# A change to a kernel

A Trainium2 kernel in Tile for eight cores. Each change is traced through the code before it is run; then its result is given, and at the end why.

## The inputs

From the reference program:

~~~python
D_MODEL = 1024
BATCH = 1
SEQ = 1024
DEPTH = 2
MEM_LEN = 256
N_BRANCH = 4
BRANCH_W = 512
BLOCK_Q = 128
A_GROUPS = 4
A_CHUNK = 128
A_GW = BRANCH_W // A_GROUPS
B_HEADS = 8
B_KV = 2
B_GQ = B_HEADS // B_KV
B_HD = 64
CMP_LEN = 32
CMP_STRIDE = 16
SEL_LEN = 64
SEL_N = 8
WIN = 256
C_HEADS = 8
C_HD = 64
M_HEADS = 4
M_HD = BRANCH_W // M_HEADS
ROPE_THETA = 10000.0
EPS = 1e-6
NEG = -1e30
BIG = 1e9
IN_SIZES = (
    BRANCH_W, BRANCH_W, BRANCH_W,
    B_HEADS * B_HD, B_KV * B_HD, B_KV * B_HD, B_KV * B_HD,
    B_KV * B_HD, B_KV * B_HD, B_KV * B_HD, B_HEADS * 3, BRANCH_W,
    C_HEADS * C_HD, C_HEADS * C_HD, C_HEADS * C_HD, C_HEADS, BRANCH_W,
    M_HEADS * M_HD, BRANCH_W,
)
D_IN = int(sum(IN_SIZES))
IN_SPLITS = tuple(int(c) for c in np.cumsum(IN_SIZES)[:-1])
kernel_name = 'hybrid_gmlp_nsa_fox_mem_block'
_drawn_inputs = setup_float32
def setup_float32(seed: int = 0) -> dict:
    key = jax.random.key(0)
    k = jax.random.split(key, 21)
    f32 = jnp.float32
    nrm = lambda kk, shape, sc: jax.random.normal(kk, shape, f32) * sc
    L, D = DEPTH, D_MODEL
    return {
        'x': nrm(k[0], (BATCH, SEQ, D), 1.0),
        'mem': nrm(k[1], (BATCH, MEM_LEN, D), 1.0),
        'w_in': nrm(k[2], (L, D, D_IN), D ** -0.5),
        'g_pre': 1.0 + nrm(k[3], (L, D), 0.02),
        'g_post': 1.0 + nrm(k[4], (L, D), 0.02),
        'g_mem': 1.0 + nrm(k[5], (L, D), 0.02),
        'w_mem_kv': nrm(k[6], (L, D, 2 * BRANCH_W), D ** -0.5),
        'a_ln_g': 1.0 + nrm(k[7], (L, BRANCH_W), 0.02),
        'a_ln_b': nrm(k[8], (L, BRANCH_W), 0.02),
        'a_ws': nrm(k[9], (L, A_GROUPS, A_CHUNK, A_CHUNK), A_CHUNK ** -0.5),
        'a_bs': 1.0 + nrm(k[10], (L, A_GROUPS, A_CHUNK), 0.1),
        'b_cmp_pos_k': nrm(k[11], (L, CMP_LEN, B_HD), 0.02),
        'b_cmp_w1_k': nrm(k[12], (L, CMP_LEN * B_HD, B_HD), (CMP_LEN * B_HD) ** -0.5),
        'b_cmp_w2_k': nrm(k[13], (L, B_HD, B_HD), B_HD ** -0.5),
        'b_cmp_pos_v': nrm(k[14], (L, CMP_LEN, B_HD), 0.02),
        'b_cmp_w1_v': nrm(k[15], (L, CMP_LEN * B_HD, B_HD), (CMP_LEN * B_HD) ** -0.5),
        'b_cmp_w2_v': nrm(k[16], (L, B_HD, B_HD), B_HD ** -0.5),
        'c_fbias': 2.0 + nrm(k[17], (L, C_HEADS), 0.5),
        'w_br': nrm(k[18], (L, N_BRANCH, BRANCH_W, D), BRANCH_W ** -0.5),
        'w_gate': nrm(k[19], (L, D, N_BRANCH, D), D ** -0.5),
        'w_o': nrm(k[20], (L, D, D), D ** -0.5),
    }
def setup_float32(seed=0):
    import zlib
    import numpy as np
    out = dict(_drawn_inputs(seed))
    spreads = {}
    factors = {'g_mem': 8.0,
     'a_ln_g': 30.481,
     'a_ln_b': 32.847,
     'b_cmp_pos_k': 64.0,
     'b_cmp_pos_v': 42.43,
     'a_bs': 4.124,
     'b_cmp_w1_k': 6.227,
     'b_cmp_w2_k': 6.236,
     'c_fbias': 3.513}
    for name, (base, spread) in spreads.items():
        noise = np.random.default_rng([zlib.crc32(name.encode()), seed]).standard_normal(out[name].shape)
        drawn = base * np.exp(spread * noise) if base else spread * noise
        out[name] = jnp.asarray(drawn.astype(out[name].dtype))
    for name, factor in factors.items():
        out[name] = (out[name] * factor).astype(out[name].dtype)
    return out
def setup_inputs():
    return {k: jnp.asarray(v).astype(jnp.bfloat16) for k, v in setup_float32(0).items()}
~~~

## The kernel

This version passes the check below. Parts that the changes do not touch are left out, as marked.

~~~python
import numpy as np
import ml_dtypes
from concourse import mybir
import concourse.bass as bass
BF = mybir.dt.bfloat16
F32 = mybir.dt.float32
I32 = mybir.dt.int32
AF = mybir.ActivationFunctionType
ALU = mybir.AluOpType
AX = mybir.AxisListType
NEG = -1e30
BIG = 1e9
EPS = 1e-6
GROUP = [list(range(8))]
CORES = ("core_a", "core_b", "hbm")
A_U, B_Q, B_KC, B_VC, B_KS, B_VS, B_KW, B_VW, B_G, B_Z = 0, 1536, 2048, 2176, 2304, 2432, 2560, 2688, 2816, 2840
C_Q, C_K, C_V, C_F, C_Z, M_Q = 3352, 3864, 4376, 4888, 4896, 5408
def input_shard_spec():
    return {
        "x": (None, CORES, None),
        "w_mem_kv": (None, None, CORES),
        "w_br": (None, None, None, CORES),
        "w_gate": (None, None, None, CORES),
    }
def _consts():
# ... lines 26 to 29 left out
    for m in range(128):
        if m % 64 < 32:
            rot[m + 32, m] = -1.0
        else:
            rot[m - 32, m] = 1.0
    mask_qk = np.where(f > p, NEG, 0.0)
# ... lines 36 to 52 left out
        rrow[r * 128:(r + 1) * 128, 96 + (r // 4) * 4:100 + (r // 4) * 4] = 1.0
    sel = np.zeros((2, 128, 64), np.float32)
    for g in range(2):
        sel[g, g * 64:(g + 1) * 64] = np.eye(64)
    s = np.arange(1024)[None, :]
    ind = (s // 64 == np.arange(16)[:, None]).astype(np.float32)
    esel = ind
    t = 512 + np.arange(4)[None, :, None] * 128 + np.arange(128)[:, None, None]
    cur = t // 64
    blk = np.arange(16)[None, None, :]
    forced = (blk == 0) | (blk == cur) | (blk == cur - 1)
    future = blk > cur
    ia = np.where(forced | future, 0.0, 1.0).reshape(128, 64)
    ib = np.where(forced, BIG, np.where(future, NEG, 0.0)).reshape(128, 64)
    cf = np.concatenate([tri01, np.ones((128, 128)), ia, ib], 1).astype(np.float32)
    g4 = (np.arange(512)[None, :] // 128 == np.arange(4)[:, None]).astype(np.float32)
    bf = ml_dtypes.bfloat16
    return cb1.astype(bf), cb2.astype(bf), esel.astype(bf), cf, g4.astype(bf), rrow, sel.astype(bf)
def weave(*gens):
    gens = list(gens)
    while gens:
        for g in list(gens):
            try:
                next(g)
            except StopIteration:
                gens.remove(g)
def take(g, n):
    for _ in range(n):
        next(g, None)
class K:
    T2 = {"junk", "h", "mp", "mpT", "fy", "nyw", "nys", "cmp", "cmp0", "cmp1", "mg", "mgt0", "mgt1", "mgt2", "mgt3", "ybT", "ycT", "nacc", "cpT", "cpn", "ya", "ym", "azs", "mzs", "vl", "mkvmine", "mq", "wsT", "kvr", "rx", "rc", "rs", "impm", "kt1", "kvs", "ga", "gq", "ge0", "ge1", "po0", "po1", "junkf", "P", "wPr", "sPa", "fPa", "sw", "sz", "fw"}
    SAME = {"yamA": "wm", "wo1": "wa2", "gt": "wa1", "wPT": "kvA", "memw": "kvA", "sPb": "ybA", "fPb": "ycA", "mgA": "hT", "wkv": "kvA", "xa0": "ycA", "xa1": "ybA"}
    gate_on = None
    def __init__(self, tc, ins, outs, P, PS):
        self.tc, self.nc, self.ins, self.out, self.P, self.PS = tc, tc.nc, ins, outs[0], P, PS
    def sb(self, shape, dt, name, bufs=1):
        tag = self.SAME.get(name, name)
        if name in self.T2:
            tag, bufs = "t2", 13
        return self.P.tile(list(shape), dt, name=name, tag=tag, bufs=bufs)
    def mm(self, dt=F32):
        n = 512 if dt == F32 else 1024
        return self.PS.tile([128, n], dt, name="mm", tag="mm", bufs=2)
    def big(self):
        return self.PS.tile([128, 1024], F32, name="big", tag="big", bufs=2)
    def small(self, dt=F32):
        n = 512 if dt == F32 else 1024
        return self.PS.tile([128, n], dt, name="small", tag="small", bufs=2)
    def mark(self):
        return len(self.nc.cur_bb.bb.instructions)
    def span(self, a, b=None, eng=None):
        return [i for i in list(self.nc.cur_bb.bb.instructions)[a:b] if eng is None or i.engine == eng]
    def hold(self, insts, behind, sync=False):
        info = mybir.DependencyInfo(mybir.DependencyClass.NoSync, mybir.DependencyReason.DATA)
        for i in insts:
            if i.engine == behind.engine and i.name != behind.name:
                self.tc.add_manual_dep(i, behind.name, info, reason="order")
    def ttr(self, out, a, b, op):
        self.nc.vector.tensor_tensor(out, a, b, op=op)
    def rsqrt16(self, v, n, name):
        nc = self.nc
        a = self.sb([128, n], F32, name + "a", 2)
        t = self.sb([128, n], F32, name + "t", 2)
# ... lines 116 to 123 left out
    def allgather(self, dst, src):
        with self.tc.collective(replica_groups=GROUP, shared_outs=[dst], sems=1) as cc:
            cc.remote_dma_broadcast_einops(dst, src, remote_sem=cc.sems[0], repeat="R p f -> S p R f")
            cc.wait_inc(cc.sems[0], 16, acquire=[dst])
    def alltoall(self, dst, src):
        with self.tc.collective(replica_groups=GROUP, shared_outs=[dst], sems=1) as cc:
            cc.remote_dma_broadcast_einops(dst, src, remote_sem=cc.sems[0], rearrange="R p S f -> S p R f")
            cc.wait_inc(cc.sems[0], 16, acquire=[dst])
    def load(self, out, in_):
        i = self.nc.sync.dma_start(out=out, in_=in_)
        if self.gate_on is not None:
            self.tc.add_manual_dep(i.ins, self.gate_on, mybir.DependencyInfo(mybir.DependencyClass.Sync, mybir.DependencyReason.DATA), reason="load behind exchange")
        return i
    def setup(self):
        nc, ins = self.nc, self.ins
# ... lines 139 to 169 left out
        E = mybir.EngineType
        self.engines = E.PE, E.DVE, E.Activation
        self.consts = cb2, e2, cf, g4, sel
    def heat(self, n, behind=None):
        ps = self.mm()
        for j in range(n):
            i = self.nc.tensor.matmul(ps[:], lhsT=self.blank[:, 0:128], rhs=self.blank[:], start=True, stop=True).ins
            if behind is not None:
                self.hold([i], behind)
    def consts_q(self):
        c2 = self.sb([128, 1024], BF, "c2")
        self.load(c2[:], self.nc.inline_tensor(self.consts[0], name="kc2")[:, :])
        self.cos, self.sin = c2[:, 0:512], c2[:, 512:1024]
    def consts_k(self):
        nc = self.nc
        cb2, e2, cfn, g4n, seln = self.consts
        self.sel = self.sb([128, 64], BF, "sel")
        self.Kb = self.sb([128, 1024], BF, "Kb")
        self.Kw = self.sb([128, 1024], BF, "Kw")
        self.load(self.sel[:], nc.inline_tensor(seln.reshape(256, 64), name="ksel")[bass.ds(self.grp * 128, 128), :])
        self.load(self.Kb[64:80, :], nc.inline_tensor(e2, name="ke2")[:, :])
        self.Qb = self.sb([128, 1024], BF, "Qb")
        self.Qw = self.sb([128, 1024], BF, "Qw")
        self.Qc = self.sb([128, 1024], BF, "Qc")
        self.Kc = self.sb([128, 1024], BF, "Kc")
        self.V = self.sb([128, 8, 3, 64], BF, "V")
        self.Kd = self.sb([128, 1040], BF, "Kd")
        nc.gpsimd.memset(self.Kd[:, 1024:1040], 0.0)
    def consts_rest(self):
        nc = self.nc
        cb2, e2, cfn, g4n, seln = self.consts
        cf = self.sb([128, 384], F32, "cf")
        self.g4 = self.sb([4, 512], BF, "g4")
        self.load(cf[:], nc.inline_tensor(cfn, name="kcf")[:, :])
        self.load(self.g4[:], nc.inline_tensor(g4n, name="kg4")[:, :])
        self.tri, self.ones = cf[:, 0:128], cf[:, 128:256]
        self.ia, self.ib = cf[:, 256:320], cf[:, 320:384]
    def load_kv(self, l):
        W = self.ins["w_in"][l].rearrange("(p t) n -> p t n", t=8)
        self.wkv = self.sb([128, 8, 768], BF, "wkv")
        self.load(self.wkv[:], W[:, :, B_KC:B_KC + 768])
    def load_a(self, l):
        ins = self.ins
        W = ins["w_in"][l].rearrange("(p t) n -> p t n", t=8)
        self.ws = self.sb([128, 4, 128], BF, "ws")
        self.load(self.ws[:], ins["a_ws"][l].rearrange("g t s -> t g s"))
        self.bs = self.sb([4, 128], BF, "bs")
        self.load(self.bs[:], ins["a_bs"][l])
        self.ln = self.sb([128, 2, 512], BF, "ln")
        self.load(self.ln[:, 0, :], ins["a_ln_g"][l].partition_broadcast(128))
        self.load(self.ln[:, 1, :], ins["a_ln_b"][l].partition_broadcast(128))
        self.wa = [None] * 3
        for j in (1, 0, 2):
            self.wa[j] = self.sb([128, 8, 512], BF, "wa%d" % j)
            self.load(self.wa[j][:], W[:, :, j * 512:(j + 1) * 512])
    def load_m(self, l):
        W = self.ins["w_in"][l].rearrange("(p t) n -> p t n", t=8)
        self.wm = self.sb([128, 8, 1024], BF, "wm")
        for c in (0, 512):
            self.load(self.wm[:, :, c:c + 512], W[:, :, M_Q + c:M_Q + c + 512])
    def cols(self, l, dst, off, n=64):
        W = self.ins["w_in"][l].rearrange("(p t) n -> p t n", t=8)
        self.load(dst, W[:, :, bass.ds(off, n)])
    def load_q(self, l):
        self.wt = self.sb([128, 8, 192], BF, "wt")
        self.cols(l, self.wt[:, :, 128:192], B_Q + self.pid * 64)
    def load_cmp(self, l, j):
        ins = self.ins
        if j == 0:
            self.w1 = self.sb([128, 32, 64], BF, "w1")
            self.w2 = self.sb([64, 2, 64], BF, "w2")
            self.pos = self.sb([32, 128], BF, "pos")
        n = "kv"[j]
        self.load(self.w1[j * 64:(j + 1) * 64], ins["b_cmp_w1_" + n][l].rearrange("(l d) e -> d l e", l=32))
        self.load(self.w2[:, j], ins["b_cmp_w2_" + n][l])
        self.load(self.pos[:, j * 64:j * 64 + 64], ins["b_cmp_pos_" + n][l])
    def load_rows(self, l):
        pid = self.pid
        wr = self.wr = self.sb([128, 8, 196], BF, "wr")
        self.cols(l, wr[:, :, 0:64], C_V + pid * 64)
        self.cols(l, wr[:, :, 64:128], C_Z + pid * 64)
        self.cols(l, wr[:, :, 128:192], B_Z + pid * 64)
        self.cols(l, wr[:, :, 192:195], B_G + pid * 3, 3)
        self.cols(l, wr[:, :, 195:196], C_F + pid, 1)
        self.cols(l, self.wt[:, :, 0:64], C_Q + pid * 64)
        self.cols(l, self.wt[:, :, 64:128], C_K + pid * 64)
        self.fb = self.sb([128, 1], BF, "fb")
        self.load(self.fb[:], self.ins["c_fbias"][l:l + 1, bass.ds(pid, 1)].partition_broadcast(128))
    def load_g(self, l):
        ins = self.ins
        self.wg = self.sb([128, 8, 4, 128], BF, "wg")[:]
        self.load(self.wg, ins["w_gate"][l].rearrange("(p t) n e -> p t n e", t=8))
    def load_up(self, l):
        ins = self.ins
        self.wam = self.sb([128, 2, 4, 128], BF, "wam")
        for j, n in enumerate((0, 3)):
            self.load(self.wam[:, j], ins["w_br"][l, n].rearrange("(p t) e -> p t e", t=4))
        self.wbc = self.sb([128, 2, 8, 128], BF, "wbc")
        for j, n in enumerate((1, 2)):
            for h in range(2):
                self.load(self.wbc[h * 64:(h + 1) * 64, j], ins["w_br"][l, n].rearrange("(r p) e -> p r e", p=64))
        self.gp = self.sb([128, 1024], BF, "gp")
        self.load(self.gp[:], ins["g_post"][l].partition_broadcast(128))
    def load_mem(self):
        nc, ins = self.nc, self.ins
        memw = self.sb([128, 3, 2048], BF, "memw")
        mem = self.mem = memw[:, 0].rearrange("p (j d) -> p j d", j=2)
        self.load(mem, ins["mem"][0].rearrange("(j p) d -> p j d", p=128))
        wk = self.wk = memw[:, 1].rearrange("p (l t e) -> p l t e", l=2, t=8)
        self.mT = memw[:, 2].rearrange("p (t m) -> p t m", t=8)
        gm = self.sb([128, 2, 8], BF, "gm")
        for l in range(2):
            self.load(wk[:, l], ins["w_mem_kv"][l].rearrange("(p t) e -> p t e", t=8))
            self.load(gm[:, l], ins["g_mem"][l].rearrange("(p t) -> p t", t=8))
        for l in range(2):
            nc.gpsimd.tensor_tensor(wk[:, l], wk[:, l], gm[:, l].unsqueeze(2).broadcast_to([128, 8, 128]), op=ALU.mult)
    def mem_kv(self):
        nc, mem, wk = self.nc, self.mem, self.wk
        ss = self.sb([128, 2], F32, "mss")
        junk = self.sb([128, 1024], BF, "junk")
        for j in range(2):
            nc.scalar.activation(junk[:], mem[:, j, :], AF.Square, accum_out=ss[:, j:j + 1])
        nc.vector.tensor_scalar(ss[:], ss[:], 1.0 / 1024, EPS, op0=ALU.mult, op1=ALU.add)
        r = self.rsqrt16(ss[:], 2, "mr")
        for j in range(2):
            nc.vector.tensor_scalar(mem[:, j, :], mem[:, j, :], r[:, j:j + 1], 1.0 / 16, op0=ALU.mult, op1=ALU.mult)
        mT = self.mT
        yield
        for j in range(2):
            pt = self.mm(BF)
            for t in range(8):
                nc.tensor.transpose(pt[:, t * 128:(t + 1) * 128], mem[:, j].rearrange("p (d t) -> p t d", t=8)[:, t, :], self.ident)
            nc.scalar.copy(mT[:, :, j * 128:(j + 1) * 128], pt[:].rearrange("p (t m) -> p t m", t=8))
            yield
        mine = self.sb([128, 2, 256], BF, "mkvmine")
        ps = self.mm()
        for l in range(2):
            for t in range(8):
                nc.tensor.matmul(ps[:, l * 256:(l + 1) * 256], lhsT=wk[:, l, t], rhs=mT[:, t, :], start=t == 0, stop=t == 7)
        nc.scalar.copy(mine[:].rearrange("p l m -> p (l m)"), ps[:])
        self.mkv = self.sb([128, 8, 512], BF, "mkv")
        self.allgather(self.mkv[:], mine[:].rearrange("p l m -> p (l m)"))
        yield
    def load_o(self, l):
        self.wo = []
        for hf in range(2):
            wo = self.sb([128, 8, 512], BF, "wo%d" % hf)
            self.load(wo[:], self.ins["w_o"][l].rearrange("(r p) n -> p r n", p=128)[:, :, hf * 512:(hf + 1) * 512])
            self.wo.append(wo)
    def mem_v(self):
        nc = self.nc
        self.mv = []
        for l in range(2):
            mv = self.sb([128, 2, 4, 128], BF, "mv%d" % l)
            pt = self.mm(BF)
            for mb in range(2):
                for h in range(4):
                    o = (mb * 4 + h) * 128
                    nc.tensor.transpose(pt[:, o:o + 128], self.mkv[:, 4 + h, l * 256 + mb * 128: l * 256 + mb * 128 + 128], self.ident)
            nc.scalar.copy(mv[:].rearrange("p a b c -> p (a b c)"), pt[:])
            self.mv.append(mv)
    def pre(self, l):
        nc, ins = self.nc, self.ins
        gpre = self.gpre[l]
        src = self.x
        if l == 0:
            src = self.xb
            self.sxx = self.sb([128, 1], F32, "sxx")
            junk = self.sb([128, 1024], BF, "junk")
            nc.scalar.activation(junk[:], src[:], AF.Square, accum_out=self.sxx[:])
            self.rx = self.rsqrt(self.sxx, 1.0 / 1024, 1, "rx0")
        h = self.sb([128, 1024], BF, "h")
        nc.vector.tensor_scalar(h[:, 0:512], src[:, 0:512], self.rx[:], None, op0=ALU.mult)
        nc.scalar.activation(h[:, 512:1024], src[:, 512:1024], AF.Copy, scale=self.rx[:])
        if l == 0:
            self.heat(13)
        pts = [self.small(BF), self.small(BF)]
        for t in (4, 0, 5, 1, 6, 2, 7, 3):
            i = nc.tensor.transpose(pts[t // 4][:, (t % 4) * 128:(t % 4 + 1) * 128], h[:].rearrange("p (d t) -> p t d", t=8)[:, t, :], self.ident)
        self.heat(6, i.ins)
        self.hT = self.sb([128, 8, 128], BF, "hT")
        for t in range(5, 8):
            nc.scalar.activation(self.hT[:, t], pts[1][:, (t - 4) * 128:(t - 3) * 128], AF.Copy, scale=gpre[:, t:t + 1])
        self.sent = nc.vector.tensor_tensor(self.hT[:, 0:4], pts[0][:, 0:512].rearrange("p (t m) -> p t m", t=4), gpre[:, 0:4].unsqueeze(2).broadcast_to([128, 4, 128]), op=ALU.mult)
        nc.vector.tensor_scalar(self.hT[:, 4], pts[1][:, 0:128], gpre[:, 4:5], None, op0=ALU.mult)
        self.hA = self.sb([128, 8, 8, 128], BF, "hA")
        self.allgather(self.hA[:].rearrange("p r t m -> p r (t m)"), self.hT[:].rearrange("p t m -> p (t m)"))
    def warm(self, func, n=24):
        w = self.sb([128, 1], F32, "warm")
        m = self.mark()
        i = self.nc.scalar.activation(w[:], self.eps[:, 0:1], func).ins
        for b in [j for j in self.span(0, m, i.engine) if j.bass_priority is not None][-n:]:
            self.hold([i], b)
    def rsqrt(self, v, scale, eps, name):
        nc = self.nc
# ... lines 365 to 368 left out
    def branch_a(self, l):
        nc = self.nc
        gel = [None, None]
        for j in (1, 0):
            gel[j] = self.sb([128, 512], F32, "ge%d" % j)
            pu = self.mm()
            for t in range(8):
                nc.tensor.matmul(pu[:], lhsT=self.hT[:, t], rhs=self.wa[j][:, t, :], start=t == 0, stop=t == 7)
            nc.scalar.activation(gel[j][:], pu[:], AF.Gelu_apprx_tanh)
            if j == 0:
# ... lines 379 to 381 left out
        for t in range(8):
            nc.tensor.matmul(pz[:], lhsT=self.hT[:, t], rhs=self.wa[2][:, t, :], start=t == 0, stop=t == 7)
        zs = self.sb([128, 512], BF, "azs")
        nc.scalar.activation(zs[:], pz[:], AF.Tanh, scale=0.5)
        nc.vector.scalar_tensor_tensor(zs[:], zs[:], 1.0, pz[:], op0=ALU.add, op1=ALU.mult)
        wsT = self.sb([128, 4, 128], BF, "wsT")
        pt = self.mm(BF)
# ... lines 389 to 411 left out
        yield
        self.yam = self.sb([128, 8, 128], BF, "yam")
        pt = self.mm(BF)
        for t in range(4):
            nc.tensor.transpose(pt[:, t * 128:(t + 1) * 128], y[:].rearrange("p (d t) -> p t d", t=4)[:, t, :], self.ident)
        nc.scalar.copy(self.yam[:, 0:4].rearrange("p t m -> p (t m)"), pt[:, 0:512])
    def branch_m(self, l):
        nc = self.nc
        pq = self.mm()
        for h in range(4):
            for t in range(8):
                nc.tensor.matmul(pq[:, h * 128:(h + 1) * 128], lhsT=self.wm[:, t, h * 128:(h + 1) * 128], rhs=self.hT[:, t], start=t == 0, stop=t == 7)
        q = self.sb([128, 4, 128], BF, "mq")
        nc.scalar.activation(q[:].rearrange("p h m -> p (h m)"), pq[:], AF.Copy, scale=128 ** -0.5)
        pz = self.mm()
        for t in range(8):
            nc.tensor.matmul(pz[:], lhsT=self.hT[:, t], rhs=self.wm[:, t, 512:1024], start=t == 0, stop=t == 7)
        zs = self.sb([128, 512], BF, "mzs")
        nc.scalar.activation(zs[:], pz[:], AF.Tanh, scale=0.5)
# ... lines 431 to 433 left out
        den = self.sb([128, 4], F32, "mden")
        p = self.sb([128, 4, 256], BF, "mp")
        for a in range(2):
            S = self.mm()
            for h in (2 * a, 2 * a + 1):
                nc.tensor.matmul(S[:, (h % 2) * 256:(h % 2 + 1) * 256], lhsT=q[:, h], rhs=self.mkv[:, h, l * 256:(l + 1) * 256], start=True, stop=True)
            nc.vector.tensor_reduce(nm[:, 2 * a:2 * a + 2], S[:].rearrange("p (h m) -> p h m", h=2), axis=AX.X, op=ALU.max, negate=True)
            for h in (2 * a, 2 * a + 1):
                nc.scalar.activation(p[:, h], S[:, (h % 2) * 256:(h % 2 + 1) * 256], AF.Exp, bias=nm[:, h:h + 1], accum_out=den[:, h:h + 1])
            yield
        pt = self.mm(BF)
        for h in range(4):
            for b in range(2):
                o = (h * 2 + b) * 128
                nc.tensor.transpose(pt[:, o:o + 128], p[:, h, b * 128:(b + 1) * 128], self.ident)
        pT = self.sb([128, 8, 128], BF, "mpT")
        nc.vector.tensor_copy(pT[:].rearrange("p a m -> p (a m)"), pt[:])
        yield
        O = self.mm()
        for h in range(4):
            for b in range(2):
                nc.tensor.matmul(O[:, h * 128:(h + 1) * 128], lhsT=pT[:, h * 2 + b], rhs=self.mv[l][:, b, h, :], start=b == 0, stop=b == 1)
        rd = self.sb([128, 4], F32, "mrd")
        nc.vector.reciprocal(rd[:], den[:])
        y = self.sb([128, 512], BF, "ym")
        self.ttr(y[:].rearrange("p (h d) -> p h d", h=4), O[:].rearrange("p (h d) -> p h d", h=4), rd[:].unsqueeze(2).broadcast_to([128, 4, 128]), ALU.mult)
        nc.vector.scalar_tensor_tensor(y[:], y[:], 0.5, zs[:], op0=ALU.mult, op1=ALU.mult)
        yield
        pt = self.mm(BF)
        for t in range(4):
            nc.tensor.transpose(pt[:, t * 128:(t + 1) * 128], y[:].rearrange("p (d t) -> p t d", t=4)[:, t, :], self.ident)
        nc.scalar.copy(self.yam[:, 4:8].rearrange("p t m -> p (t m)"), pt[:, 0:512])
        self.yamA = self.sb([128, 8, 8, 128], BF, "yamA")
        self.allgather(self.yamA[:].rearrange("p r t m -> p r (t m)"), self.yam[:].rearrange("p t m -> p (t m)"))
    def kv_own(self, l):
        nc = self.nc
        pp = [self.mm(), self.mm()]
        for ps, c, n in ((pp[0], 0, 512), (pp[1], 512, 256)):
            for t in range(8):
                nc.tensor.matmul(ps[:, 0:n], lhsT=self.hT[:, t], rhs=self.wkv[:, t, c:c + n], start=t == 0, stop=t == 7)
        kinds = [pp[0][:, 0:256], pp[0][:, 256:512], pp[1][:, 0:256]]
        rr = self.rr
        t1 = self.sb([128, 3, 128], F32, "kt1")
        t2 = self.sb([128, 3, 128], F32, "fy")
        kr = self.sb([128, 4, 128], BF, "kvr")
        own = self.sb([128, 768], BF, "kvs")
        for k in range(3):
            src = kinds[k][:, 0:128].rearrange("p (a j) -> p a j", j=32)
            self.ttr(t1[:, k].rearrange("p (a j) -> p a j", j=32), src, rr[:, 0:32].unsqueeze(1).broadcast_to([128, 4, 32]), ALU.mult)
            for h in range(2):
                self.ttr(t2[:, k].rearrange("p (a j) -> p a j", j=32)[:, h::2, :], src[:, 1 - h::2, :],
                         rr[:, 32 + h * 32:64 + h * 32].unsqueeze(1).broadcast_to([128, 2, 32]), ALU.mult)
            self.ttr(kr[:, k], t1[:, k], t2[:, k], ALU.add)
        nc.scalar.copy(kr[:, 3], pp[0][:, 128:256])
        for j in range(2):
            nc.scalar.copy(own[:, 512 + j * 128:640 + j * 128], kinds[1 + j][:, 128:256])
        pt = self.small(BF)
        for k in range(4):
            nc.tensor.transpose(pt[:, k * 128:(k + 1) * 128], kr[:, k], self.ident)
        self.sent = nc.scalar.copy(own[:, 0:512], pt[:, 0:512])
        self.kvA = self.sb([128, 8, 768], BF, "kvA")
        self.allgather(self.kvA[:], own[:])
    def kv_take(self):
        nc, kvA = self.nc, self.kvA
        for c in range(2):
            ps = self.mm()
            for o, k in ((0, 0), (64, 3)):
                nc.tensor.matmul(ps[o:o + 64, :], lhsT=self.sel[:], rhs=kvA[:, c * 4:(c + 1) * 4, k * 128:(k + 1) * 128], start=True, stop=True)
            (nc.vector.tensor_copy if c else nc.scalar.copy)(self.Kd[:, c * 512:(c + 1) * 512], ps[:])
        ps = self.big()
        for c in range(2):
            for o, k in ((0, 1), (64, 2)):
                nc.tensor.matmul(ps[o:o + 64, c * 512:(c + 1) * 512], lhsT=self.sel[:], rhs=kvA[:, c * 4:(c + 1) * 4, k * 128:(k + 1) * 128], start=True, stop=True)
        nc.scalar.copy(self.Kb[0:64, :], ps[0:64, :])
        nc.scalar.copy(self.Kw[0:64, :], ps[64:128, :])
        for j in range(2):
            nc.gpsimd.tensor_copy(self.V[:, :, 1 + j, :], kvA[:, :, bass.ds(512 + j * 128 + self.grp * 64, 64)])
    def compress_bias(self):
        nc = self.nc
        pt = self.small(BF)
        nc.tensor.transpose(pt[:, 0:32], self.pos[:], self.ident[0:32, 0:32])
        posT = self.sb([128, 32], BF, "posT")
        nc.vector.tensor_copy(posT[:], pt[:, 0:32])
        self.cb = self.sb([64, 2], F32, "cb")
        self.cbh = self.sb([64, 2], F32, "cbh")
        pb = [self.small(), self.small()]
        for lo in range(32):
            for j in range(2):
                h = slice(j * 64, j * 64 + 64)
                nc.tensor.matmul(pb[j][0:64, 0:1], lhsT=self.w1[h, lo, :], rhs=posT[h, lo:lo + 1], start=lo == 0, stop=lo == 31)
        for j in range(2):
            nc.vector.tensor_copy(self.cb[:, j:j + 1], pb[j][0:64, 0:1])
        nc.vector.tensor_scalar(self.cbh[:], self.cb[:], 0.5, None, op0=ALU.mult)
    def compress(self, l):
        nc = self.nc
        pc = [self.small(), self.small()]
        for lo in range(32):
            for j in range(2):
                h = slice(j * 64, j * 64 + 64)
                nc.tensor.matmul(pc[j][0:64, 0:64], lhsT=self.w1[h, lo, :], rhs=self.Kd[h, lo:lo + 1009:16], start=lo == 0, stop=lo == 31)
        hh = self.sb([64, 192], BF, "chh")
        th = self.sb([64, 128], F32, "cth")
        hb = self.sb([64, 128], F32, "chb")
        for j in range(2):
            s = slice(j * 64, j * 64 + 64)
            nc.scalar.activation(th[:, s], pc[j][0:64, 0:64], AF.Tanh, scale=0.5, bias=self.cbh[:, j:j + 1])
            nc.vector.tensor_scalar(hb[:, s], pc[j][0:64, 0:64], self.cb[:, j:j + 1], None, op0=ALU.add)
        nc.vector.scalar_tensor_tensor(hh[:, 0:128], th[:], 1.0, hb[:], op0=ALU.add, op1=ALU.mult)
        nc.vector.tensor_copy(hh[:, 128:192], hh[:, 64:128])
        p2 = self.small()
        nc.tensor.matmul(p2[0:64, 0:64], lhsT=self.w2[:, 0, :], rhs=hh[:, 0:64], start=True, stop=True)
        nc.tensor.matmul(p2[:, 64:128], lhsT=hh[:, 64:192], rhs=self.w2[:, 1, :], start=True, stop=True)
        self.kcmp = self.sb([64, 64], BF, "kcmp")
        self.vcmp = self.sb([128, 64], BF, "vcmp")
        nc.scalar.activation(self.kcmp[:], p2[0:64, 0:64], AF.Copy, scale=0.5)
        nc.scalar.activation(self.vcmp[:], p2[:, 64:128], AF.Copy, scale=0.5)
    def proj_q(self):
        nc, Qb = self.nc, self.Qb
        ps = self.mm()
        for t in range(8):
            for hf in range(2):
                nc.tensor.matmul(ps[hf * 64:hf * 64 + 64, :], lhsT=self.wt[:, t, 128:192], rhs=self.hA[:, hf * 4:(hf + 1) * 4, t, :], start=t == 0, stop=t == 7)
        xb = self.sb([128, 512], BF, "rx")
        self.qcopy = nc.scalar.activation(xb[:], ps[:], AF.Copy, scale=0.125)
        pr = self.small()
        nc.tensor.matmul(pr[:], lhsT=self.rot, rhs=xb[:], start=True, stop=True)
        xc = self.sb([128, 512], BF, "rc")
        rs = self.sb([128, 512], BF, "rs")
        self.ttr(xc[:], xb[:], self.cos, ALU.mult)
        self.ttr(rs[:], pr[:], self.sin, ALU.mult)
        for hf in range(2):
            h = slice(hf * 64, hf * 64 + 64)
            self.ttr(Qb[0:64, hf * 512:(hf + 1) * 512], xc[h], rs[h], ALU.add)
            nc.gpsimd.tensor_copy(self.Qw[0:64, hf * 512:(hf + 1) * 512], Qb[0:64, hf * 512:(hf + 1) * 512])
    def proj_rows(self):
        nc, V = self.nc, self.V
        zt = self.zs = self.sb([128, 8, 128], BF, "zt")
        self.gf = self.sb([128, 8, 4], F32, "gf")
        for b in range(4):
            pr = self.mm()
            for k in range(2):
                for t in range(8):
                    nc.tensor.matmul(pr[:, k * 256:k * 256 + 196], lhsT=self.hA[:, 2 * b + k, t, :], rhs=self.wr[:, t, :], start=t == 0, stop=t == 7)
            pv = pr[:].rearrange("p (k n) -> p k n", k=2)
            s2 = slice(2 * b, 2 * b + 2)
            nc.scalar.copy(V[:, s2, 0, :], pv[:, :, 0:64])
            nc.vector.tensor_copy(self.gf[:, s2, :], pv[:, :, 192:196])
            nc.scalar.activation(zt[:, s2, :], pv[:, :, 64:192], AF.Tanh, scale=0.5)
            nc.vector.scalar_tensor_tensor(zt[:, s2, :], zt[:, s2, :], 1.0, pv[:, :, 64:192], op0=ALU.add, op1=ALU.mult)
            yield
    def proj_c(self):
        nc = self.nc
        for hf in range(2):
            ps = self.mm()
            s = slice(hf * 512, (hf + 1) * 512)
            for t in range(8):
                nc.tensor.matmul(ps[:], lhsT=self.wt[:, t, 0:128], rhs=self.hA[:, hf * 4:(hf + 1) * 4, t, :], start=t == 0, stop=t == 7)
            nc.scalar.activation(self.Qc[0:64, s], ps[0:64, :], AF.Copy, scale=0.125)
            nc.scalar.copy(self.Kc[0:64, s], ps[64:128, :])
    def split(self, dst_hi, dst_lo, src, tmp, mul=1.0):
        nc = self.nc
        nc.vector.tensor_copy(dst_hi, src)
        self.ttr(tmp, src, dst_hi, ALU.subtract)
        nc.vector.tensor_copy(dst_lo, tmp)
    def scatter_rows(self, dst, X, blocks, n, copy):
        nc = self.nc
        w = blocks[-1] - blocks[0] + 1
        ps = self.big()
        for b in blocks:
            nc.tensor.matmul(ps[64:64 + n, b * 128:(b + 1) * 128], lhsT=X[:, b, 0:n], rhs=self.ident, start=True, stop=True)
        lo, hi = blocks[0] * 128, (blocks[-1] + 1) * 128
        copy(dst[64:64 + n, lo:hi], ps[64:64 + n, lo:hi])
    def attend(self, Q, Kt, rows, vi, name):
        nc = self.nc
# ... lines 608 to 611 left out
        def at(i):
            o = i * (i + 1) // 2
            return (pa, o) if i < 3 else (pb, o - 6)
        def turn(i, p):
            pt = self.small(BF)
# ... lines 617 to 620 left out
            if i % 2:
                nc.scalar.copy(d, pt[:, 0:(i + 1) * 128])
            else:
                nc.vector.tensor_copy(d, pt[:, 0:(i + 1) * 128])
        last = None
        for i in range(8):
            S = self.big()
# ... lines 628 to 640 left out
        O = self.small()
# ... lines 642 to 658 left out
    def fox_decay2(self):
# ... lines 660 to 671 left out
        X = self.sb([128, 8, 3], BF, "fX")
# ... lines 673 to 677 left out
        nc.vector.tensor_copy(X[:, :, 2], t1[:])
        self.scatter_rows(Kc, X, list(range(8)), 3, nc.scalar.copy)
        nc.gpsimd.memset(Qc[64:67, :], 1.0)
    def fox(self):
        nc = self.nc
        O, den = yield from self.attend(self.Qc, self.Kc, 67, 0, "f")
        rd = self.sb([128, 8], F32, "frd")
        nc.vector.reciprocal(rd[:], den[:])
        w = self.sb([128, 8, 64], F32, "fw")
        nc.vector.scalar_tensor_tensor(w[:], self.zs[:, :, 0:64], 0.5, rd[:].unsqueeze(2).broadcast_to([128, 8, 64]), op0=ALU.mult, op1=ALU.mult)
        yc = self.sb([128, 4, 2, 64], BF, "yc")
        Ov = O[:].rearrange("p (b d) -> p b d", d=64)
        for a in range(2):
            b4 = slice(a * 4, a * 4 + 4)
            self.ttr(yc[:, :, a, :], Ov[:, b4], w[:, b4], ALU.mult)
        self.ycA = self.sb([128, 8, 512], BF, "ycA")
        self.send_heads(yc, self.ycA, "ycT")
    def cmp_half(self, a):
        nc, Qb = self.nc, self.Qb
        S = self.small()
# ... lines 698 to 713 left out
    def nsa_scores(self):
        nc = self.nc
        p, r = self.cmp_half(1)
        self.ttr(p[:], p[:], r, ALU.mult)
        ib = self.sb([128, 4, 16], F32, "impb")
        nc.vector.tensor_reduce(ib[:], p[:].rearrange("p n (j k) -> p n j k", k=4), axis=AX.X, op=ALU.add)
        self.scored = nc.vector.tensor_tensor(ib[:, :, 1:16], ib[:, :, 1:16], p[:, :, 3:63:4], op=ALU.add)
        self.impA = self.sb([128, 8, 64], F32, "impA")
        self.allgather(self.impA[:], ib[:].rearrange("p n j -> p (n j)"))
        pn = self.pn = self.sb([128, 8, 64], BF, "cpn")
        nc.scalar.copy(pn[:, 4:8], p[:])
    def nsa_early(self):
        p, r = self.cmp_half(0)
        self.ttr(self.pn[:, 0:4], p[:], r, ALU.mult)
    def nsa_pick(self):
# ... lines 729 to 742 left out
        X = self.sb([128, 8, 16], BF, "nX")
# ... lines 744 to 748 left out
    def nsa_sel(self):
        nc = self.nc
        O, den = yield from self.attend(self.Qb, self.Kb, 80, 1, "s")
        rd = self.sb([128, 8], F32, "srd")
        nc.vector.reciprocal(rd[:], den[:])
        self.ttr(rd[:], rd[:], self.g[:, :, 1], ALU.mult)
        w = self.sb([128, 8, 64], F32, "sw")
        z = self.zs[:, :, 64:128]
        self.ttr(w[:], z, rd[:].unsqueeze(2).broadcast_to([128, 8, 64]), ALU.mult)
        self.ttr(self.acc[:], self.acc[:], z, ALU.mult)
        y = self.sb([128, 8, 64], F32, "sz")
        self.ttr(y[:], O[:].rearrange("p (b d) -> p b d", d=64), w[:], ALU.mult)
        yb = self.sb([128, 4, 2, 64], BF, "yb")
        for a in range(2):
            b4 = slice(a * 4, a * 4 + 4)
            self.ttr(yb[:, :, a, :], self.acc[:, b4], y[:, b4], ALU.add)
        self.ybA = self.sb([128, 8, 512], BF, "ybA")
        self.send_heads(yb, self.ybA, "ybT")
    def nsa_win(self):
        nc, Qw = self.nc, self.Qw
        mx = self.sb([128, 8], F32, "nmw")
        den = self.wden = self.sb([128, 8], F32, "wden")
        wPT = self.wPT = self.sb([128, 8, 3, 128], BF, "wPT")
        def turn(b, p):
            pt = self.small(BF)
            m = []
            for k in range(2):
                i = 2 * b + k
                for j in range(min(i, 2) + 1):
                    nc.tensor.transpose(pt[:, (k * 3 + j) * 128:(k * 3 + j + 1) * 128], p[:, k, j * 128:(j + 1) * 128], self.ident)
            pv = pt[:, 0:768].rearrange("p (k j m) -> p k j m", k=2, j=3)
            if b:
                nc.vector.tensor_copy(wPT[:, 2 * b:2 * b + 2], pv)
            else:
                nc.scalar.copy(wPT[:, 0, 0], pv[:, 0, 0])
                nc.scalar.copy(wPT[:, 1, 0:2], pv[:, 1, 0:2])
        last = None
        for b in range(4):
            W = self.big()
            p = self.sb([128, 2, 384], BF, "wPr")
            for k in range(2):
                i = 2 * b + k
                lo = max(0, i - 2)
                n = (i - lo + 1) * 128
                o = k * 512
                nc.tensor.matmul(W[:, o:o + n], lhsT=Qw[0:64, i * 128:(i + 1) * 128], rhs=self.Kw[0:64, lo * 128:(i + 1) * 128], start=True, stop=False)
                if i >= 2:
                    nc.tensor.matmul(W[:, o:o + 128], lhsT=self.ident, rhs=self.win_qk, start=False, stop=False)
                nc.tensor.matmul(W[:, o + n - 128:o + n], lhsT=self.ident, rhs=self.mask_qk, start=False, stop=True)
                if b == 0:
                    nc.vector.tensor_reduce(mx[:, i:i + 1], W[:, o:o + n], axis=AX.X, op=ALU.max, negate=True)
            if b > 0:
                nc.vector.tensor_reduce(mx[:, 2 * b:2 * b + 2], W[:].rearrange("p (k n) -> p k n", k=2)[:, :, 0:384], axis=AX.X, op=ALU.max, negate=True)
            for k in range(2):
                i = 2 * b + k
                n = (min(i, 2) + 1) * 128
                nc.scalar.activation(p[:, k, 0:n], W[:, k * 512:k * 512 + n], AF.Exp, bias=mx[:, i:i + 1], accum_out=den[:, i:i + 1])
            if last:
                turn(*last)
            last = (b, p)
            yield
        turn(*last)
    def nsa_cmp_win(self):
# ... lines 812 to 815 left out
        pt = self.small(BF)
# ... lines 817 to 828 left out
        O = self.small()
        for i in range(8):
            lo = max(0, i - 2)
            for j in range(lo, i + 1):
                nc.tensor.matmul(O[:, i * 64:(i + 1) * 64], lhsT=self.wPT[:, i, j - lo], rhs=self.V[:, j, 2, :], start=j == lo, stop=j == i)
        rd = self.sb([128, 8], F32, "wrd")
        nc.vector.reciprocal(rd[:], self.wden[:])
# ... lines 836 to 841 left out
        pt = self.small(BF)
# ... lines 843 to 847 left out
    def gates(self):
        nc = self.nc
        self.gt = self.sb([128, 4, 1024], BF, "gt")
        for n in (0, 3, 1, 2):
            for hf in range(2):
                ps = self.mm()
                for t in range(8):
                    nc.tensor.matmul(ps[:], lhsT=self.wg[:, t, n, :], rhs=self.hA[:, hf * 4:(hf + 1) * 4, t, :], start=t == 0, stop=t == 7)
                nc.scalar.activation(self.gt[:, n, hf * 512:(hf + 1) * 512], ps[:], AF.Tanh, scale=0.5)
                yield
    def merge(self):
        nc = self.nc
        mg = self.sb([128, 1024], BF, "mg")
        tt = [self.sb([128, 1024], BF, "mgt%d" % n) for n in range(4)]
        def gated(n, s, ps):
            nc.vector.scalar_tensor_tensor(tt[n][:, s], self.gt[:, n, s], 1.0, ps[:], op0=ALU.add, op1=ALU.mult)
        H = [slice(0, 512), slice(512, 1024)]
        for j, n in enumerate((0, 3)):
            for hf in range(2):
                ps = self.mm()
                for t in range(4):
                    nc.tensor.matmul(ps[:], lhsT=self.wam[:, j, t, :], rhs=self.yamA[:, hf * 4:(hf + 1) * 4, j * 4 + t, :], start=t == 0, stop=t == 3)
                gated(n, H[hf], ps)
        self.ttr(tt[0][:], tt[0][:], tt[3][:], ALU.add)
        for j, A in ((0, self.ybA), (1, self.ycA)):
            pp = [self.mm(), self.mm()]
            for r in range(8):
                for hf in range(2):
                    h = slice(hf * 64, hf * 64 + 64)
                    i = nc.tensor.matmul(pp[hf][:], lhsT=self.wbc[h, j, r, :], rhs=A[h, r, :], start=r == 0, stop=r == 7)
            for hf in range(2):
                gated(j + 1, H[hf], pp[hf])
                d = mg if j == 1 else tt[0]
                self.ttr(d[:, H[hf]], tt[0][:, H[hf]], tt[j + 1][:, H[hf]], ALU.add)
        self.heat(16, i.ins)
        self.mgA = self.sb([128, 8, 128], BF, "mgA")
        self.alltoall(self.mgA[:], mg[:].rearrange("p (s m) -> p s m", s=8))
    def post(self, l):
        nc = self.nc
        ss = self.sb([128, 2], F32, "oss")
        so = self.sb([128, 2], F32, "oso")
        sx = self.sb([128, 2], F32, "osx")
        self.warm(AF.Sqrt)
        po = []
        late = []
        for hf in range(2):
            ps = self.mm()
            s = slice(hf * 512, (hf + 1) * 512)
            for r in range(8):
                last = nc.tensor.matmul(ps[:], lhsT=self.mgA[:, r, :], rhs=self.wo[hf][:, r, :], start=r == 0, stop=r == 7)
            junk = self.sb([128, 512], BF, "junk")
            nc.scalar.activation(junk[:], ps[:], AF.Square, accum_out=ss[:, hf:hf + 1])
            o = self.sb([128, 512], F32, "po%d" % hf)
            self.ttr(o[:], ps[:], self.gp[:, s], ALU.mult)
            po.append(o)
            if l == 0 and hf == 1:
                self.heat(14, last.ins)
            if l == 0:
                junk = self.sb([128, 512], BF, "junk")
                i = nc.scalar.activation(junk[:], o[:], AF.Square, accum_out=so[:, hf:hf + 1])
                junk = self.sb([128, 512], F32, "junkf")
                j = nc.vector.tensor_tensor_reduce(junk[:], o[:], self.x[:, s], 1.0, 0.0, ALU.mult, ALU.add, sx[:, hf:hf + 1])
                late = [i.ins, j.ins]
        total = self.sb([128, 1], F32, "osum")
        i = nc.vector.tensor_tensor(total[:], ss[:, 0:1], ss[:, 1:2], op=ALU.add).ins
        m = self.mark()
        r = self.rsqrt(total, 1.0 / 1024, 4, "or")
        self.hold(late, i)
        self.hold(late, self.span(m)[0])
        if l == 0:
            self.ttr(so[:, 0:1], so[:, 0:1], so[:, 1:2], ALU.add)
            nc.vector.tensor_scalar(sx[:, 0:1], sx[:, 0:1], sx[:, 1:2], 2.0, op0=ALU.add, op1=ALU.mult)
            v = self.sb([128, 1], F32, "ov")
            nc.vector.scalar_tensor_tensor(v[:], so[:, 0:1], r[:], sx[:, 0:1], op0=ALU.mult, op1=ALU.add)
            nc.vector.scalar_tensor_tensor(v[:], v[:], r[:], self.sxx[:], op0=ALU.mult, op1=ALU.add)
            nc.vector.tensor_scalar(v[:], v[:], 0.0, None, op0=ALU.max)
            self.rx = self.rsqrt(v, 1.0 / 1024, 1, "rx1")
            for hf in range(2):
                s = slice(hf * 512, (hf + 1) * 512)
                nc.vector.scalar_tensor_tensor(self.x[:, s], po[hf][:], r[:], self.x[:, s], op0=ALU.mult, op1=ALU.add)
            return
        xo = self.sb([128, 1024], BF, "xb")
        xa = [self.sb([128, 8, 512], BF, "xa%d" % hf) for hf in range(2)]
        for hf in range(2):
            s = slice(hf * 512, (hf + 1) * 512)
            nc.vector.scalar_tensor_tensor(xo[:, s], po[hf][:], r[:], self.x[:, s], op0=ALU.mult, op1=ALU.add)
        with self.tc.collective(replica_groups=GROUP, shared_outs=[a[:] for a in xa], sems=2) as cc:
            for hf in range(2):
                cc.remote_dma_broadcast_einops(xa[hf][:], xo[:, hf * 512:(hf + 1) * 512], remote_sem=cc.sems[hf], repeat="R p f -> S p R f")
            for hf in range(2):
                cc.wait_inc(cc.sems[hf], 16, acquire=[xa[hf][:]])
        for hf in range(2):
            nc.sync.dma_start(out=self.out[0].rearrange("(r p) d -> p r d", p=128)[:, :, hf * 512:(hf + 1) * 512], in_=xa[hf][:])
class Layer(K):
    def layer(self, l):
        PE, DVE, ACT = self.engines
        A, M, G, S, F, R, W = self.branch_a(l), self.branch_m(l), self.gates(), self.nsa_sel(), self.fox(), self.proj_rows(), self.nsa_win()
        MEM = self.mem_kv() if l == 0 else iter(())
        self.load_kv(l)
        if l == 1:
            self.load_q(l)
        self.pre(l)
        if l == 0:
            self.gate_on = self.sent.ins.name
            self.load_q(l)
            self.consts_q()
        else:
            self.load_cmp(l, 0)
            self.load_cmp(l, 1)
            self.load_rows(l)
            self.load_a(l)
        self.kv_own(l)
        if l == 1:
            take(A, 1)
            self.compress_bias()
        else:
            self.gate_on = self.sent.ins.name
            self.consts_k()
            self.load_cmp(l, 0)
            self.load_cmp(l, 1)
            self.load_rows(l)
            self.consts_rest()
        self.load_g(l)
        self.proj_q()
        if l == 1:
            take(A, 1)
        m = self.mark()
        self.kv_take()
        took = self.span(m, None, PE)[-1]
        if l == 0:
            self.compress_bias()
        self.compress(l)
        self.nsa_scores()
        if l == 0:
            self.gate_on = self.scored.ins.name
            self.load_a(l)
            self.load_mem()
        m = self.mark()
        take(R, 9)
        self.proj_c()
        self.fox_decay()
        self.hold(self.span(m, None, PE), took)
        m = self.mark()
        self.nsa_pick()
        lastp = self.span(m, None, PE)[-1]
        m = self.mark()
        self.nsa_early()
        self.fox_decay2()
        self.load_m(l)
        self.load_up(l)
        take(S, 1)
        take(G, 1)
        take(S, 1)
        if l == 0:
            take(A, 1)
        for j in range(8):
            take(F, 1)
            take(S, 1)
            if j < 5:
                take(G, 1)
            if j < 4:
                take(A, 1)
            if l == 1:
                take(M, 1)
            elif j < 3:
                take(MEM, 1)
            else:
                if j == 3:
                    take(MEM, 1)
                    self.mem_v()
                take(M, 2)
            if j in ((1, 2, 3, 4) if l else (3, 4, 5)):
                take(W, 1)
            if j == 3:
                self.load_o(l)
            if j == 5:
                weave(W)
                self.nsa_cmp_win()
        weave(S, M, A)
        weave(F, G)
        later = self.span(m)
        for b in (self.picked.ins, lastp):
            self.hold(later, b)
        self.merge()
        self.post(l)
        self.gate_on = None
def kernel(tc, ins, outs):
    with tc.sbuf_pool(name="sb", bufs=1) as P, tc.psum_pool(name="ps", bufs=1) as PS:
        k = Layer(tc, ins, outs, P, PS)
        k.setup()
        for l in range(2):
            k.layer(l)
~~~

## The check

Each version is built for the chip and then run in the instruction-level simulator with its race detector on. The run must end, and the outputs must be finite and agree with the reference within bounds. A version can fail by a data race, a semaphore race, a deadlock, NaN or inf, wrong values, a read of memory that it has not written, or a refusal by the build. The simulator fills memory that was never written with NaN and refuses most reads of bytes that still belong to an earlier tile. Tile gives a tile its slot at its first write; tiles of one tag take their slots in the order in which the code first writes them, while other ready work may be reordered; a deadlock over slots is found when the kernel is built.

## Change 1, to the kernel above

~~~diff
--- before.py
+++ after.py
@@ -210,7 +210,6 @@
         self.load(self.wkv[:], W[:, :, B_KC:B_KC + 768])
     def load_a(self, l):
         ins = self.ins
-        W = ins["w_in"][l].rearrange("(p t) n -> p t n", t=8)
         self.ws = self.sb([128, 4, 128], BF, "ws")
         self.load(self.ws[:], ins["a_ws"][l].rearrange("g t s -> t g s"))
         self.bs = self.sb([4, 128], BF, "bs")
@@ -219,9 +218,10 @@
         self.load(self.ln[:, 0, :], ins["a_ln_g"][l].partition_broadcast(128))
         self.load(self.ln[:, 1, :], ins["a_ln_b"][l].partition_broadcast(128))
         self.wa = [None] * 3
-        for j in (1, 0, 2):
-            self.wa[j] = self.sb([128, 8, 512], BF, "wa%d" % j)
-            self.load(self.wa[j][:], W[:, :, j * 512:(j + 1) * 512])
+    def load_wa(self, l, j):
+        W = self.ins["w_in"][l].rearrange("(p t) n -> p t n", t=8)
+        self.wa[j] = self.sb([128, 8, 512], BF, "wa%d" % j)
+        self.load(self.wa[j][:], W[:, :, j * 512:(j + 1) * 512])
     def load_m(self, l):
         W = self.ins["w_in"][l].rearrange("(p t) n -> p t n", t=8)
         self.wm = self.sb([128, 8, 1024], BF, "wm")
@@ -306,7 +306,7 @@
         for l in range(2):
             for t in range(8):
                 nc.tensor.matmul(ps[:, l * 256:(l + 1) * 256], lhsT=wk[:, l, t], rhs=mT[:, t, :], start=t == 0, stop=t == 7)
-        nc.scalar.copy(mine[:].rearrange("p l m -> p (l m)"), ps[:])
+        self.mkvsent = nc.scalar.copy(mine[:].rearrange("p l m -> p (l m)"), ps[:])
         self.mkv = self.sb([128, 8, 512], BF, "mkv")
         self.allgather(self.mkv[:], mine[:].rearrange("p l m -> p (l m)"))
         yield
@@ -462,7 +462,7 @@
         pt = self.mm(BF)
         for t in range(4):
             nc.tensor.transpose(pt[:, t * 128:(t + 1) * 128], y[:].rearrange("p (d t) -> p t d", t=4)[:, t, :], self.ident)
-        nc.scalar.copy(self.yam[:, 4:8].rearrange("p t m -> p (t m)"), pt[:, 0:512])
+        self.yamsent = nc.scalar.copy(self.yam[:, 4:8].rearrange("p t m -> p (t m)"), pt[:, 0:512])
         self.yamA = self.sb([128, 8, 8, 128], BF, "yamA")
         self.allgather(self.yamA[:].rearrange("p r t m -> p r (t m)"), self.yam[:].rearrange("p t m -> p (t m)"))
     def kv_own(self, l):
@@ -878,7 +878,7 @@
             for hf in range(2):
                 gated(j + 1, H[hf], pp[hf])
                 d = mg if j == 1 else tt[0]
-                self.ttr(d[:, H[hf]], tt[0][:, H[hf]], tt[j + 1][:, H[hf]], ALU.add)
+                self.mgsent = nc.vector.tensor_tensor(d[:, H[hf]], tt[0][:, H[hf]], tt[j + 1][:, H[hf]], op=ALU.add)
         self.heat(16, i.ins)
         self.mgA = self.sb([128, 8, 128], BF, "mgA")
         self.alltoall(self.mgA[:], mg[:].rearrange("p (s m) -> p s m", s=8))
@@ -943,19 +943,25 @@
         PE, DVE, ACT = self.engines
         A, M, G, S, F, R, W = self.branch_a(l), self.branch_m(l), self.gates(), self.nsa_sel(), self.fox(), self.proj_rows(), self.nsa_win()
         MEM = self.mem_kv() if l == 0 else iter(())
+        if l == 1:
+            self.gate_on = self.mkvsent.ins.name
+            self.load_q(l)
+            self.load_cmp(l, 0)
+            self.load_cmp(l, 1)
+            self.load_rows(l)
+            self.load_a(l)
+            self.load_wa(l, 0)
+            self.gate_on = self.yamsent.ins.name
         self.load_kv(l)
         if l == 1:
-            self.load_q(l)
+            self.gate_on = self.mgsent.ins.name
+            self.load_wa(l, 1)
+            self.load_g(l)
         self.pre(l)
         if l == 0:
             self.gate_on = self.sent.ins.name
             self.load_q(l)
             self.consts_q()
-        else:
-            self.load_cmp(l, 0)
-            self.load_cmp(l, 1)
-            self.load_rows(l)
-            self.load_a(l)
         self.kv_own(l)
         if l == 1:
             take(A, 1)
@@ -967,7 +973,7 @@
             self.load_cmp(l, 1)
             self.load_rows(l)
             self.consts_rest()
-        self.load_g(l)
+            self.load_g(l)
         self.proj_q()
         if l == 1:
             take(A, 1)
@@ -975,13 +981,18 @@
         self.kv_take()
         took = self.span(m, None, PE)[-1]
         if l == 0:
+            m = self.mark()
             self.compress_bias()
+            self.hold(self.span(m, None, PE), took)
         self.compress(l)
         self.nsa_scores()
+        self.gate_on = self.scored.ins.name
         if l == 0:
-            self.gate_on = self.scored.ins.name
+            self.load_mem()
             self.load_a(l)
-            self.load_mem()
+            self.load_wa(l, 1)
+            self.load_wa(l, 0)
+        self.load_wa(l, 2)
         m = self.mark()
         take(R, 9)
         self.proj_c()
@@ -996,27 +1007,32 @@
         self.load_m(l)
         self.load_up(l)
         take(S, 1)
+        take(MEM, 1)
         take(G, 1)
         take(S, 1)
-        if l == 0:
-            take(A, 1)
         for j in range(8):
             take(F, 1)
             take(S, 1)
             if j < 5:
                 take(G, 1)
-            if j < 4:
-                take(A, 1)
-            if l == 1:
-                take(M, 1)
-            elif j < 3:
-                take(MEM, 1)
-            else:
+            if l == 0:
+                if j == 0:
+                    take(MEM, 2)
+                if j == 1:
+                    take(A, 2)
+                    take(MEM, 1)
+                if j > 1:
+                    take(A, 1)
                 if j == 3:
                     take(MEM, 1)
                     self.mem_v()
-                take(M, 2)
-            if j in ((1, 2, 3, 4) if l else (3, 4, 5)):
+                if j > 2:
+                    take(M, 2)
+            else:
+                if j < 4:
+                    take(A, 1)
+                take(M, 1)
+            if j in ((1, 2, 3, 4) if l else (2, 3, 4, 5)):
                 take(W, 1)
             if j == 3:
                 self.load_o(l)
~~~

### Trace

1. Hunks, in order.
- `load_a` loses its wa loop. `load_wa(l, j)` loads one `wa%d` tile [128, 8, 512] BF; tags wa0, wa1, wa2.
- `mkvsent`, `yamsent`, `mgsent` name three existing instructions. No buffer changes.
- The head of layer 1 issues load_q, load_cmp, load_rows, load_a and wa0 behind `mkvsent`, wkv behind `yamsent`, and wa1 and wg behind `mgsent`.
- The later layer 1 loads are removed; `load_g` after `kv_own` is kept for layer 0 only.
- Layer 0's `compress_bias` PE instructions are held behind `took`.
- After `nsa_scores`, layer 0 calls load_mem, load_a, wa1, wa0; both layers then load wa2, behind `scored`.
- In layer 0 the first `take(A, 1)` before the j loop is removed. MEM gets one take before G, two at j=0, one at j=1, one at j=3. A gets two takes at j=1, then one per trip. W starts at j=2. This moves use of the PSUM tag mm, and of tags t2, kvA and wa1.

2. The new names. `self.mkvsent = nc.scalar.copy(...)` has the same form as `self.sent = nc.scalar.copy(...)`, whose `.ins.name` is already read. `mgsent` has the form of `scored`. `mkvsent` is set by layer 0's MEM, `yamsent` by layer 0's M, `mgsent` in `merge`. All three precede `layer(1)`, so each name exists at its read. The replaced `self.ttr` has the same operands on the same engine.

3. Layer 1's early loads. Do they overwrite live layer 0 data? wt and wr are last read by `proj_q`, `proj_c` and `proj_rows`, and w1 by `compress`; wa0 is read by branch A, which has ended by `weave(S, M, A)`. The tile dependences hold each load until its slot is released. wkv takes tag kvA after wPT, whose reads are in `nsa_cmp_win` at j=5 of layer 0. wa1 takes its tag after layer 0's gt, whose last read is `gated` in `merge`. Each wait points to earlier code, so these close.

4. Is `self.wa[2]` read in layer 1 while it is still None? Two takes of A precede `self.load_wa(l, 2)`. The yields around `if j == 0:` are in left-out lines, so this place cannot be settled from the text and carries no finding.

5. The hold on `compress_bias`. `took` is the last PE instruction of `kv_take`; the held span begins after it. The edge goes backwards in program order and `kv_take` reads nothing that `compress_bias` makes. It closes.

6. Tag kvA in layer 0: wkv, kvA, memw, wPT. memw is written after `kv_take`. MEM's fourth segment, with the last reads of `wk` and `mT`, comes at j=1: one take before G, two at j=0, one at j=1. W first runs at j=2, and the first `turn`, which writes wPT, runs in W's second take at j=3. The code order memw's last read, then wPT's first write, holds.

7. Tag wa2 in layer 0: wa2, then wo1. `load_o` stands at j=3. By then A has had 2 + 1 + 1 takes, the last of them earlier in the same trip. How many segments reach `pz` is partly left out; nothing further follows here.

8. Tag wa1 in layer 0. `SAME` holds `"gt": "wa1"`, and `sb` gives it `bufs=1`, since neither name is in `T2`. wa1 is first written by `self.load_wa(l, 1)` after `nsa_scores`. gt is first written by the first activation of `gates`, `nc.scalar.activation(self.gt[:, n, ...], ps[:], ...)`, in `take(G, 1)` before the loop. gt needs the only slot, so it waits until every reader of wa1 has finished. The readers are the matmuls `rhs=self.wa[j][:, t, :]` for j=1, in A's first segment.

9. Before the change, could that inversion resolve? The first G segment took one mm bank, its activation waiting for gt. Next came `take(S, 1)`, then `take(A, 1)`. A's `pu = self.mm()` could use the second of the two mm slots. Its matmuls read wa1, the tile was released and gt got its slot. The attention generator's left-out lines are not needed for the printed mm order that follows. So the old order needed A's first mm tile to come before G's second.

10. After the change, the printed users of mm in layer 0, in code order from G's start:
- `take(MEM, 1)`: up to its first yield, no mm tile.
- `take(G, 1)`: ps1, n=0, hf=0.
- j=0, `take(G, 1)`: ps2, n=0, hf=1.
- j=0, `take(MEM, 2)`: two tiles `pt = self.mm(BF)`.
- j=1, `take(G, 1)`: ps3.
- j=1, `take(A, 2)`: `pu` for wa1, then `pu` for wa0.
mm has `bufs=2`.

11. Run by hand. The G matmuls fill ps1 in one slot and ps2 in the other; they need only wg and hA. ps1's sole reader is the activation into `gt[:, 0, 0:512]`, and ps2's the activation into `gt[:, 0, 512:1024]`. Both wait for gt's slot, which wa1 holds. MEM's first `pt` is the next mm tile; no slot is free. A's `pu` comes later under the same tag and may not overtake, because tiles of one tag are first written in code order.

12. Is there another way out? wa1 could be released only by the A matmuls, and those write `pu`. Another slot for gt does not exist with one buffer. No earlier segment of A runs in layer 0: the `take(A, 1)` calls after `kv_own` and `proj_q` stand under `if l == 1`, and the one before the loop is deleted. Reordering other ready work frees neither mm slot. The cycle is: gt waits for wa1's release; the release waits for A's matmul; the matmul waits for pu's slot; that slot waits for ps1 and ps2 to be read; those reads write gt.

13. Layer 1 for comparison: `take(A, 1)` after `kv_own` runs before any G segment, so wa1's reader precedes gt there. The cycle belongs to layer 0 only.

14. The t2 order shifts too: A now runs one take further behind M in layer 0. Several of A's and attend's tiles are in left-out lines, so the 13 slots cannot be totalled; no finding.

15. Weighing: step 4 is unsettled, while the slot cycle of steps 8 to 12 rests on printed lines and is met on every schedule. Slot deadlocks are found when the kernel is built, so the forecast is a deadlock over tags wa1 and mm in layer 0, before any simulation.

Verdict before the run: it deadlocks (chance of passing: 4 in 100).

### Result

The version deadlocked.

~~~text
concourse.bass_interp.DeadlockException: Deadlock detected!
Tile gt_757 (needed by I-767, InstActivation from kernel.py::856) is waiting for a slot of tag 'wa1' of pool 'sb' (bufs=1); all of that tag's slots are held by wa1_516.
Tile mm_807 (needed by I-808, InstMatmult from kernel.py::301) is waiting for a slot of tag 'mm' (without tag= or offset=, a tile's tag is its name) of pool 'ps' (bufs=2); all of that tag's slots are held by mm_758, mm_797.
Tile big_978 (needed by I-980, InstMatmult from kernel.py::794) is waiting for a slot of tag 'big' (without tag= or offset=, a tile's tag is its name) of pool 'ps' (bufs=2); all of that tag's slots are held by big_905, big_915.
Tile wo1_1129 (needed by I-1130, InstDMACopy from kernel.py::133) is waiting for a slot of tag 'wa2' of pool 'sb' (bufs=1); all of that tag's slots are held by wa2_520.
If the tiles on a line above must be live at the same time, raise bufs= for their tag or give some of them another tag.
Core 0, ins I-809, InstMatmult from kernel.py::301 deadlocked waiting for instruction I-808, InstMatmult from kernel.py::301 to start in instruction I-809
Core 0, ins I-810, InstMatmult from kernel.py::301 deadlocked waiting for instruction I-809, InstMatmult from kernel.py::301 to start in instruction I-810
Core 0, ins I-812, InstMatmult from kernel.py::301 deadlocked waiting for instruction I-810, InstMatmult from kernels/tile_own_0
~~~

## Why change 1 failed

Another version passed the same check. Against the failing version:

~~~diff
--- before.py
+++ after.py
@@ -81,7 +81,7 @@
         next(g, None)
 class K:
     T2 = {"junk", "h", "mp", "mpT", "fy", "nyw", "nys", "cmp", "cmp0", "cmp1", "mg", "mgt0", "mgt1", "mgt2", "mgt3", "ybT", "ycT", "nacc", "cpT", "cpn", "ya", "ym", "azs", "mzs", "vl", "mkvmine", "mq", "wsT", "kvr", "rx", "rc", "rs", "impm", "kt1", "kvs", "ga", "gq", "ge0", "ge1", "po0", "po1", "junkf", "P", "wPr", "sPa", "fPa", "sw", "sz", "fw"}
-    SAME = {"yamA": "wm", "wo1": "wa2", "gt": "wa1", "wPT": "kvA", "memw": "kvA", "sPb": "ybA", "fPb": "ycA", "mgA": "hT", "wkv": "kvA", "xa0": "ycA", "xa1": "ybA"}
+    SAME = {"yamA": "wm", "wo0": "wa0", "wo1": "wa2", "wPT": "kvA", "memw": "kvA", "sPb": "ybA", "fPb": "ycA", "mgA": "hT", "wkv": "kvA", "xa0": "ycA", "xa1": "ybA"}
     gate_on = None
     def __init__(self, tc, ins, outs, P, PS):
         self.tc, self.nc, self.ins, self.out, self.P, self.PS = tc, tc.nc, ins, outs[0], P, PS
@@ -950,13 +950,13 @@
             self.load_cmp(l, 1)
             self.load_rows(l)
             self.load_a(l)
-            self.load_wa(l, 0)
+            self.load_wa(l, 1)
             self.gate_on = self.yamsent.ins.name
         self.load_kv(l)
         if l == 1:
             self.gate_on = self.mgsent.ins.name
-            self.load_wa(l, 1)
             self.load_g(l)
+            self.load_wa(l, 0)
         self.pre(l)
         if l == 0:
             self.gate_on = self.sent.ins.name
~~~

The build stops on a cycle over the tags wa1 and mm in layer 0. `"gt": "wa1"` puts `gt` and `wa1` in one slot, because `sb` passes `bufs=1` for them. wa1_516 is written by `self.load_wa(l, 1)`, and its readers are the matmuls in branch A's first segment. The change deletes the layer 0 `take(A, 1)` that stood before the j loop and, in the loop, gives A its first takes at j=1, so A first runs at j=1.

Before that, `take(G, 1)` runs before the loop and again at j=0. It fills mm_758 and mm_797, the only two mm slots. Both are drained by activations into `gt`; the first, I-767, waits for the slot that wa1_516 holds. At j=0 `take(MEM, 2)` asks for mm_807, written by the transposes of `mem_kv` (I-808), and finds none free. A's `pu = self.mm()` comes later under that tag and cannot overtake. So wa1_516 is never released.

The wo1 and big lines are likely followers of the same stall.

The rule: a slot is not freed before its holder's readers have finished, and, as the text of the check says, tiles of a tag are first written in code order.

The passing kernel had the same sharing; its early `take(A, 1)` took the second mm slot. The repair drops `gt` from `SAME`, which removes the cycle, and puts `wo0` in wa0's tag. Its other lines exchange the places of the wa0 and wa1 loads in layer 1, which has no part in this layer 0 cycle.

On a chip. The build stops while the instructions are being ordered, so no program exists and nothing reaches a chip.

The trace in hindsight. The forecast was right, by the right cause. Steps 8 to 12 decided it; the message names the same holders: wa1_516, mm_758, mm_797.

Step 14 is false beyond j=3: "A now runs one take further behind M in layer 0". Before M's first take at j=3, A has had 4 takes against 5, but after j=4 it has had 5 in both versions, and after j=5 it has had 6 against 5.

Step 4 rested on left-out lines. The passing version keeps `self.load_wa(l, 2)` where it stood, so its run settles that the two early takes in layer 1 do not read a missing wa2. Step 14's doubt over the t2 slots also rested on left-out lines.

To carry over. When a change moves a generator's takes, list the first writes of each shared tag in the new code order, and check that the readers which free one tag's slot need no slot of another tag that is already filled by tiles waiting on the first.
